# A change to a kernel

A Trainium2 kernel in raw Bass. Each change is traced through the code before it is run; then its result is given, and at the end why.

## The inputs

From the reference program:

~~~python
D_MODEL = 1024
BATCH = 1
SEQ = 256
DEPTH = 2
DEC_BATCH = 1
DEC_SEQ = 512
PAST_LEN = 128
N_MIXERS = 2
D_FF = 2816
FFN_RESIDUAL_WEIGHT = 0.5
CONV_WIDTH = 31
CONV_HALF = CONV_WIDTH // 2
N_HEADS = 8
QK_NOPE_DIM = 128
QK_ROPE_DIM = 64
V_HEAD_DIM = 128
Q_LORA_RANK = 384
KV_LORA_RANK = 256
ROPE_THETA = 10000.0
Q_BLOCK = 128
NORM_EPS = 1e-6
kernel_name = 'hybrid_conformer_mla_encoder'
_drawn_inputs = setup_inputs
def setup_inputs(seed: int = 0) -> dict:
    key = jax.random.key(seed)
    ks = iter(jax.random.split(key, 64))
    def w(shape, fan_in):
        return jax.random.normal(next(ks), shape, jnp.float32) * fan_in ** -0.5
    def g(n):
        return 1.0 + 0.01 * jax.random.normal(next(ks), (n,), jnp.float32)
    def b(n):
        return 0.01 * jax.random.normal(next(ks), (n,), jnp.float32)
    p = {}
    p['x_prompt'] = jax.random.normal(next(ks), (BATCH, SEQ, D_MODEL), jnp.float32)
    p['x_sample'] = jax.random.normal(next(ks), (DEC_BATCH, DEC_SEQ, D_MODEL), jnp.float32)
    def add_ffn(prefix):
        p[prefix + '_pre_g'] = g(D_MODEL)
        p[prefix + '_w_gate'] = w((D_MODEL, D_FF), D_MODEL)
        p[prefix + '_w_up'] = w((D_MODEL, D_FF), D_MODEL)
        p[prefix + '_w_down'] = w((D_FF, D_MODEL), D_FF)
        p[prefix + '_post_g'] = g(D_MODEL)
    add_ffn('l0_ffn1')
    p['l0_mix_pre_g'] = g(D_MODEL)
    p['l0_conv_w_pw1'] = w((D_MODEL, 2 * D_MODEL), D_MODEL)
    p['l0_conv_b_pw1'] = b(2 * D_MODEL)
    p['l0_conv_w_dw'] = w((CONV_WIDTH, D_MODEL), CONV_WIDTH)
    p['l0_conv_b_dw'] = b(D_MODEL)
    p['l0_conv_ln_g'] = g(D_MODEL)
    p['l0_conv_ln_b'] = b(D_MODEL)
    p['l0_conv_w_pw2'] = w((D_MODEL, D_MODEL), D_MODEL)
    p['l0_conv_b_pw2'] = b(D_MODEL)
    p['l0_mix_post_g'] = g(D_MODEL)
    add_ffn('l0_ffn2')
    add_ffn('l1_ffn1')
    p['l1_mix_pre_g'] = g(D_MODEL)
    p['l1_mla_w_dq'] = w((D_MODEL, Q_LORA_RANK), D_MODEL)
    p['l1_mla_q_norm_g'] = g(Q_LORA_RANK)
    p['l1_mla_w_uq'] = w((Q_LORA_RANK, N_HEADS * (QK_NOPE_DIM + QK_ROPE_DIM)), Q_LORA_RANK)
    p['l1_mla_w_dkv'] = w((D_MODEL, KV_LORA_RANK + QK_ROPE_DIM), D_MODEL)
    p['l1_mla_kv_norm_g'] = g(KV_LORA_RANK)
    p['l1_mla_w_uk'] = w((KV_LORA_RANK, N_HEADS * QK_NOPE_DIM), KV_LORA_RANK)
    p['l1_mla_w_uv'] = w((KV_LORA_RANK, N_HEADS * V_HEAD_DIM), KV_LORA_RANK)
    p['l1_mla_w_o'] = w((N_HEADS * V_HEAD_DIM, D_MODEL), N_HEADS * V_HEAD_DIM)
    p['l1_mix_post_g'] = g(D_MODEL)
    add_ffn('l1_ffn2')
    return p
def setup_inputs(seed=0):
    import zlib
    import numpy as np
    out = dict(_drawn_inputs(seed))
    spreads = {}
    factors = {'l0_ffn1_pre_g': 7.749,
     'l0_ffn1_post_g': 8.0,
     'l0_mix_pre_g': 7.321,
     'l0_conv_b_pw1': 4.33,
     'l0_conv_ln_g': 5.233,
     'l0_conv_ln_b': 4.063,
     'l0_mix_post_g': 7.168,
     'l0_ffn2_pre_g': 8.0,
     'l0_ffn2_post_g': 8.0,
     'l1_ffn1_pre_g': 8.0,
     'l1_ffn1_post_g': 8.0,
     'l1_mix_pre_g': 8.0,
     'l1_mla_q_norm_g': 8.0,
     'l1_mla_kv_norm_g': 8.0,
     'l1_mix_post_g': 64.0,
     'l1_ffn2_pre_g': 64.0,
     'l1_ffn2_post_g': 64.0,
     'l0_conv_b_dw': 4.219,
     'l0_conv_b_pw2': 3.575}
    for name, (base, spread) in spreads.items():
        noise = np.random.default_rng([zlib.crc32(name.encode()), seed]).standard_normal(out[name].shape)
        drawn = base * np.exp(spread * noise) if base else spread * noise
        out[name] = __import__('jax').numpy.asarray(drawn.astype(out[name].dtype))
    for name, factor in factors.items():
        out[name] = (out[name] * factor).astype(out[name].dtype)
    return out
~~~

## The kernel

This version passes the check below. Parts that the changes do not touch are left out, as marked.

~~~python
from contextlib import ExitStack
import concourse.bass as bass
from concourse import mybir
F32 = mybir.dt.float32
F32R = mybir.dt.float32r
I32 = mybir.dt.int32
ALU = mybir.AluOpType
ACT = mybir.ActivationFunctionType
AX_X = mybir.AxisListType.X
P = 128
D_MODEL = 1024
KT = D_MODEL // P
D_FF = 2816
PROMPT, SAMPLE = 256, 512
TOK = PROMPT + SAMPLE
TILES = TOK // P
HALF = TOK // 2
WIDE = 512
EPS = 1e-6
SUBS = ("ffn", "conv", "ffn", "ffn", "mla", "ffn")
CHUNKS = D_FF // P
FFN_BLOCKS = ((0, 4), (4, 2), (6, 4), (10, 4), (14, 4), (18, 4))
PLAIN = 4
FFNS = [b for b, kind in enumerate(SUBS) if kind == "ffn"]
# ... lines 25 to 31 stand in the diff
POOLED = [sum(g - 1 for g in POOL_TAPS[:c]) for c in range(9)]
PAD = TAPS // 2
SEG = PROMPT + 2 * PAD
PADDED = SEG + SAMPLE + 2 * PAD
CONV_OUT = PADDED - 2 * PAD
PART = CONV_OUT // 2
# ... lines 38 to 40 left out
Q_RANK, KV_RANK = 384, 256
# ... lines 42 to 45 left out
SCALE = float(NOPE + ROPE) ** -0.5
# ... lines 47 to 54 left out
def factor(b):
    return 0.5 if SUBS[b] == "ffn" else 1.0
# ... lines 57 to 61 left out
def place_units():
    for b, kind in enumerate(SUBS):
# ... lines 64 to 79 left out
        else:
            for c0, n in FFN_BLOCKS:
                for c in range(c0, c0 + n, 2):
                    if c < PLAIN:
# ... lines 84 to 88 left out
                turn = group([("row", b, c, h) for h in range(2) for c in range(c0, c0 + n, 2)], 4,
# ... lines 90 to 97 left out
def blocks(b):
    return FFN_BLOCKS if SUBS[b] == "ffn" else ROW_BLOCKS
def column_unit(b, c):
    return UNIT0[b] + 2 * c if SUBS[b] == "conv" else UNIT["column", b, c, 0]
def row_unit(b, c, h=0):
    if SUBS[b] == "ffn":
        return UNIT["row", b, c // 2 * 2, h]
    return UNIT0[b] + (2 * KT if SUBS[b] == "conv" else 15) + c
# ... lines 106 to 119 left out
SUMS_READY = {i: SUM_STEPS.index((i, "p")) + 1 for i in range(1, 5)}
# ... lines 121 to 126 left out
class Plan:
    def __init__(self):
# ... lines 129 to 131 left out
        self.pairs = {}
        self.lat, self.lat_turn = {}, {}
        self.up_start, self.up_end, self.out_start, self.out_end = [], [], [], []
# ... lines 135 to 141 left out
    def add(self, us, *step):
        self.steps.append(step)
        self.clock += us
# ... lines 145 to 164 left out
def plan():
# ... lines 166 to 180 left out
    def down(b, n, t, h, j):
        c0, nc = blocks(b)[n]
        d = len(s.d)
        s.d[b, n, t, h] = d
        ffn, last = SUBS[b] == "ffn", n == len(blocks(b)) - 1
        s.weights(until=row_unit(b, c0 + nc - 1, 1 if last else h))
        s.add(0.68 * nc, "down", b, n, t, h, j, d)
        if t == TILES - 1 and ffn:
            for c in range(c0, c0 + nc, 2):
                s.free(row_unit(b, c, h), "out", d + 1)
        elif t == TILES - 1 and h == 1:
            for c in range(c0, c0 + nc):
                s.free(row_unit(b, c), "out", d + 1)
        s.weights()
    def products(b, c, g):
        m, u = len(s.pairs), UNIT["pair", b, c, g, 0]
        s.pairs[b, c, g] = m
# ... lines 198 to 200 left out
            for k, last in ((0, 2), (2, 4), (3, 5), (1, 6)):
                if i == last:
                    s.free(u + k, "pair", 7 * m + i + 1)
            if (c, g, i) == (CHUNKS - 2, 1, 3):
                s.add(0, "reload", b)
            s.weights()
# ... lines 207 to 229 stand in the diff
        if SUBS[b] == "ffn" and b > 0:
            s.add(0, "spill", b, t)
    def convolution(b):
        dve = pool = s.clock
        at_d, at_p, inputs = [0, 0], [0, 0], [0]
        tapped, added = {0: 0.0, KT - 1: 0.0}, {}
# ... lines 236 to 240 left out
        def pool_until(clock):
            nonlocal pool
            while pool < clock and at_p[0] < inputs[0]:
# ... lines 244 to 247 left out
                if at_p[1] == POOL_TAPS[c]:
# ... lines 249 to 300 left out
    def opening(b, order):
        for i, (c, half) in enumerate(order):
# ... lines 303 to 305 left out
            if SUBS[b] == "conv" and i == 1:
                middle = [("turn", b, 4)]
            if SUBS[b] == "ffn" and i == 3:
                middle = [("turn", b, 5)] + [("spill", b, 5)] * (b > 0)
            up(b, c, half, middle)
            s.add(0, "take" if SUBS[b] == "ffn" else "glu", b, c, half, s.q[b, c, half])
            if i == 0 and b > 0:
                s.add(0, "pre", b, 5)
            if SUBS[b] == "conv":
# ... lines 315 to 320 left out
    for b, kind in enumerate(SUBS):
# ... lines 322 to 333 left out
        if kind == "ffn":
            first = [(c, half) for half in range(2) for c in range(PLAIN)]
            number_ups(b, first)
            opening(b, first)
            for n, (c0, nc) in enumerate(FFN_BLOCKS):
                for c in range(max(c0, PLAIN), c0 + nc, 2):
                    for g in range(2):
                        products(b, c, g)
                if n < len(FFN_BLOCKS) - 1:
                    for h in range(2):
                        for t in range(TILES):
                            down(b, n, t, h, TILES * h + t)
# ... lines 346 to 348 left out
        elif kind == "conv":
            first = [(c, half) for half in range(2) for c in range(2)]
            rest = [(c, half) for c in range(2, KT) for half in range(2)]
            number_ups(b, first + rest)
            opening(b, first[:2])
            convolution(b)
            s.weights(until=row_unit(b, 7))
# ... lines 356 to 366 stand in the diff
                    s.add(0.9, "stats", t + 4)
            last_down(b)
        else:
            q_parts = iter(range(TILES))
            kv_parts = iter(range(TILES))
            def lat_turn(which, t):
# ... lines 373 to 438 left out
            for t in range(TILES):
                for h in range(2):
                    down(b, 0, t, h, 2 * t + h)
# ... lines 442 to 444 left out
        s.out_end.append(len(s.d))
    return s
def trunk(nc, x_in, weights, vectors, rows, rope_in, ident_in, y_out, x_kept):
    work = plan()
    with ExitStack() as ctx:
        place, spot = [(nc.sbuf_base + 31) // 32 * 32], {}
        def sbuf(name, shape, dt=F32):
# ... lines 452 to 454 left out
            spot[name] = place[0]
            place[0] += (size + 31) // 32 * 32
            return nc.alloc_sbuf_tensor_at(name, shape, dt, offset=spot[name])
        def over(name, shape, offset, dt=F32):
            return nc.alloc_sbuf_tensor_at(name, shape, dt, offset=offset)
        def sem(name):
            return ctx.enter_context(nc.semaphore(name))
        x = sbuf("x", [P, TILES, D_MODEL])
        xn = sbuf("xn", [P, 2, KT, TOK], F32R)
        y = sbuf("y", [P, TILES, D_MODEL])
        hid = sbuf("hid", [P, 2, 4, TOK], F32R)
        w_hi = sbuf("w_hi", [P, RING, D_MODEL], F32R)
        w_stage = sbuf("w_stage", [P, RING, D_MODEL])
        w_lo = over("w_lo", [P, RING, D_MODEL], spot["w_stage"], F32R)
        g_pre = sbuf("g_pre", [P, D_MODEL])
        g_post = sbuf("g_post", [P, D_MODEL])
        act_out = sbuf("act_out", [P, 2, WIDE])
        junk = sbuf("junk", [P, D_MODEL])
# ... lines 473 to 482 left out
        sums = {1: over("sum1", [P, 2, 4, HALF], spare, F32R), 2: over("sum2", [P, 2, 4, HALF], spot["x"], F32R),
                3: over("sum3", [P, 2, 4, HALF], spot["x"] + block_bytes, F32R), 4: xn[:, :, 0:4, 0:HALF]}
        raw_sums = {i: over(f"raw_sum{i}", [P, 2, 4, HALF], at) for i, at in (
            (1, spare), (2, spot["x"]), (3, spot["x"] + block_bytes))}
        raw_sums[4] = over("raw_sum4", [P, 2, KT, TOK], spot["xn"])[:, :, 0:4, 0:HALF]
        first_p, r_sum, u_sum = (over(n, [P, HALF], spare + block_bytes + i * HALF * 4)
# ... lines 489 to 494 stand in the diff
        tap_w = over("tap_w", [P, 2, max(PE_TAPS), P], spare + (2 * CONV_OUT * 4 + 31) // 32 * 32)
        tap_out = [t[:, 0:CONV_OUT] for t in (y[:, 4, :], y[:, 5, :], junk)]
        xh = over("xh", [P, 2, D_MODEL], spare)
        zs = over("zs", [P, 2, KT, P], spare + 2 * D_MODEL * 4)
        lat_tok = over("lat_tok", [P, TILES, Q_RANK + KV_RANK], spare)
        lat = over("lat", [P, 2, LAT, TOK], spot["y"], F32R)
        lat_g = over("lat_g", [P, Q_RANK + KV_RANK], spot["hid"] + 4 * TOK * 4)
        qn = over("qn", [P, 2, 2, TOK], spot["hid"] + 4 * TOK * 4, F32R)
        kn = over("kn", [P, 2, 2, TOK], spot["w_hi"] + 4 * D_MODEL * 4, F32R)
        val = over("val", [P, 2, 2, TILES, VDIM], spot["w_stage"] + 4 * D_MODEL * 4, F32R)
        qr7 = [over("qr7_hi", [P, TOK], spot["g_pre"], F32R), over("qr7_lo", [P, TOK], spot["junk"], F32R)]
        probs = over("probs", [P, 3, SAMPLE], spare)
        pt = [[over("pt0_hi", [P, KEYS, 2 * P], spot["w_hi"] + 7 * D_MODEL * 4, F32R),
               over("pt0_lo", [P, KEYS, 2 * P], spot["w_stage"] + 7 * D_MODEL * 4, F32R)],
              [over("pt1_hi", [P, KEYS, 2 * P], spare + 3 * SAMPLE * 4, F32R),
               over("pt1_lo", [P, KEYS, 2 * P], spare + 3 * SAMPLE * 4 + KEYS * 2 * P * 4, F32R)]]
        assert room >= max(2 * CONV_OUT * 4 + 2 * max(PE_TAPS) * P * 4 + 32, 4 * D_MODEL * 4,
                           TILES * (Q_RANK + KV_RANK) * 4, 3 * SAMPLE * 4 + 2 * KEYS * 2 * P * 4), room
        ps = ctx.enter_context(nc.psum_tensor("ps", [P, 8, WIDE], F32))
        x_loaded = [sem(f"x_loaded{t}") for t in range(TILES)]
# ... lines 515 to 518 left out
        up_full, act_done, prod_done, h_hi, up_done = (
            sem(n) for n in ("up_full", "act_done", "prod_done", "h_hi", "up_done"))
        out_full, y_done, y_sq, y_gain, x_done, x_sq = (
            sem(n) for n in ("out_full", "y_done", "y_sq", "y_gain", "x_done", "x_sq"))
# ... lines 523 to 525 left out
        pair_full, pair_first, pair_sum, gate_done, pair_prod, pair_hi, pair_done = (sem(n) for n in (
            "pair_full", "pair_first", "pair_sum", "gate_done", "pair_prod", "pair_hi", "pair_done"))
# ... lines 528 to 543 left out
        pv_full, o_hi, o_done, stored = sem("pv_full"), sem("o_hi"), sem("o_done"), sem("stored")
        def cols(half):
            return slice(half * HALF, (half + 1) * HALF)
        def toks(t):
            return slice(t * P, (t + 1) * P)
        def half_row(h):
            return slice(h * WIDE, (h + 1) * WIDE)
        def v(name, k):
            return vec[:, VEC[name] + k:VEC[name] + k + 1]
        def norm_no(b, t):
            return b * TILES + t
# ... lines 555 to 558 left out
        def input_block(name, i, k):
            if name[0] == "S":
                return sums[int(name[1])][:, i, k, :]
            return xn[:, i, 4 * (int(name[2]) - 1) + k, cols(2 - int(name[1]))]
        def sum_parts(b, i, part):
            def block(n, j):
                return (sums[n][:, j] if isinstance(n, int) else
                        xn[:, j, 4 * (int(n[1]) - 1):4 * int(n[1]), cols(2 - int(n[0]))]).bitcast(F32)
# ... lines 567 to 578 left out
        def unit_columns(u):
            return WIDE if sum_group(u) == u - 3 else D_MODEL
        def hid_chunk(c):
            return c - max(s for s, _ in FFN_BLOCKS if s <= c)
        def wait_free(engine, u):
            if before(u) is None:
                return
            what, n = work.freed[before(u)]
# ... lines 587 to 598 left out
        def qr(h, i, rows_, cols_):
            return xn[rows_, i, h + 1, cols_] if h + 1 < HEADS else qr7[i][rows_, cols_]
        def own_rows(h):
            return slice(h % 2 * ROPE, (h % 2 + 1) * ROPE)
        def rope_places(t):
            def places(i):
                even = [(xn[0:ROPE, i, 1:8:2, toks(t)], (0, 4))]
                odd = [(xn[ROPE:P, i, 2:7:2, toks(t)], (0, 3)), (qr7[i][ROPE:P, toks(t)].rearrange(
# ... lines 607 to 621 left out
        def _(sp):
            def row(to, n, loaded):
                sp.dma_start(to, rows[n:n + 1, :].broadcast_to([P, D_MODEL])).then_inc(loaded, 16)
            def load(u):
                sp.dma_start(w_stage[:, SLOT[u], :], weights[WHERE[u]]).then_inc(w_loaded[SLOT[u]], 16)
            def load_x(t):
                sp.dma_start(x[:, t, :], x_in[toks(t), :]).then_inc(x_loaded[t], 16)
            load_x(0)
            row(g_pre[:, :], PRE_ROW, pre_loaded)
            sp.dma_start(ident[:, :], ident_in).then_inc(ident_loaded, 16)
# ... lines 632 to 642 left out
            row(g_post[:, :], POST_ROW, post_loaded)
            sp.dma_start(vec[:, :], vectors).then_inc(vec_loaded, 16)
            sp.dma_start(rope[:, :, :, :], rope_in).then_inc(rope_loaded, 16)
            load(6)
            load(7)
            for u in [i for i in range(RING, UNITS) if LOADED[i]]:
                for b, kind in enumerate(SUBS):
                    middle = UNIT0[b] + (KV_UNIT[1] if kind == "mla" else 9)
                    if u == middle and b > 0:
                        sp.wait_ge(y_gain, TILES * b)
                        row(g_post[:, :], POST_ROW + b, post_loaded)
                    if u == middle and kind != "mla" and b + 1 < len(SUBS):
                        sp.wait_ge(xn_ready, TILES * (b + 1))
                        row(g_pre[:, :], PW2_ROW if kind == "conv" else PRE_ROW + b + 1, pre_loaded)
                if u == UNIT0[2]:
                    sp.wait_ge(y_done, work.out_start[1] + 2 * TILES)
                    row(g_pre[:, :], PRE_ROW + 2, pre_loaded)
                if u == UNIT0[4] + LATENT_W:
                    sp.wait_ge(out_full, work.out_end[3])
                    sp.dma_start(lat_g[:, 0:Q_RANK], rows[Q_ROW:Q_ROW + 1, 0:Q_RANK].broadcast_to([P, Q_RANK])
                                 ).then_inc(lat_g_loaded, 16)
                    sp.dma_start(lat_g[:, Q_RANK:], rows[KV_ROW:KV_ROW + 1, 0:KV_RANK].broadcast_to([P, KV_RANK])
                                 ).then_inc(lat_g_loaded, 16)
                wait_free(sp, u)
# ... lines 667 to 676 stand in the diff
            for kind, *at in work.steps:
                if kind == "split":
                    done[0] += 1
                elif kind == "rope_q" and at[0] < 4:
                    done[1] += 4
                if kind == "rope_q" and at[0] < 4:
# ... lines 683 to 703 left out
                elif kind == "sums":
# ... lines 705 to 708 left out
                        wait_free(pool, u + 2 + i)
                    pool.tensor_tensor(t12[:, 0:WIDE], b2[:, 0:WIDE], b1[:, 0:WIDE], ALU.subtract).then_inc(w_sum, 1)
                    pool.wait_ge(w_sum, n + 1)
                    pool.tensor_tensor(t12[:, WIDE:], b2[:, WIDE:], t12[:, 0:WIDE], ALU.subtract).then_inc(w_sum, 1)
                    pool.tensor_tensor(b2[:, 0:WIDE], b2[:, WIDE:], b2[:, 0:WIDE], ALU.subtract).then_inc(w_sum, 1)
                    pool.wait_ge(w_sum, n + 2)
# ... lines 715 to 726 stand in the diff
                        n = PRODUCTS[c] + k
                        pool.wait_ge(product_done, n + 1)
                        if k == 1 and c >= 2:
                            pool.wait_ge(conv_done, c - 1)
                        if k > 1:
                            pool.wait_ge(pool_added, POOLED[c] + k - 1)
                        so_far = tap_out[(n - 1) % 3] if k == 1 else pacc[:, c % 2, :]
                        pool.tensor_tensor(pacc[:, c % 2, :], so_far, tap_out[n % 3], ALU.add).then_inc(pool_added, 1)
                elif kind == "back":
                    t, = at
                    for i in range(2):
                        k = slice(4 * i, 4 * i + 4)
                        pool.wait_ge(ln_hi, 2 * t + i + 1)
                        pool.tensor_tensor(xn[:, 1, k, toks(t)], zs[:, t % 2, k, :], xn[:, 0, k, toks(t)].bitcast(F32),
                                           ALU.subtract).then_inc(ln_done, 1)
        @block.tensor
        def _(pe):
# ... lines 744 to 749 left out
            def unit(u, c0, n):
                return [t[:, SLOT[u], c0:c0 + n] for t in (w_hi, w_lo)]
            def flat(s0, s1, c0, n):
                return [t[:, s0:s1, :].rearrange("p a n -> p (a n)")[:, c0:c0 + n] for t in (w_hi, w_lo)]
            def up(b, c, half, part, q):
                bank, u, r = 2 * (q % 2), column_unit(b, c), q - work.up_start[b]
                if part == 0:
                    pe.wait_ge(w_split, u + 2)
                    pe.wait_ge(turn_done, 2 * norm_no(b, 3 * half + 3))
                    if r < 2:
                        if b > 0:
                            pe.wait_ge(y_done, work.out_end[b - 1] - 4 + 2 * r)
                    else:
                        pe.wait_ge(up_done, q - 1)
                for k in range(4 * part, 4 * part + 4):
                    for g in range(2):
                        mm = mm3(ps[:, bank + g, 0:HALF], unit(u + g, k * P, P), both(xn, k, cols(half)),
# ... lines 767 to 769 left out
            def winograd(b, c, g, i, m):
                u, (a, w) = UNIT["pair", b, c, g, 0], PRODUCTS7[i]
                unit_, column = PAIR_UNIT[w]
                if i == 0:
                    pe.wait_ge(pair_done if g else gate_done, 4 * (m // 2))
                pe.wait_ge(w_split, u + (1, 3, 3, 3, 3, 4, 4)[i])
                if a[0] == "S":
                    pe.wait_ge(sum_step, 16 * FFNS.index(b) + SUMS_READY[int(a[1])])
                if i == 3:
                    pe.wait_ge(pair_first, m + 1)
                elif i == 5 and g:
                    pe.wait_ge(pair_done, 4 * (m // 2) + 1)
# ... lines 782 to 784 left out
                    mm = mm3(ps[:, PAIR_BANKS[g][i % 3], 0:HALF], unit(u + unit_, column * WIDE + k * P, P),
                             [input_block(a, j, k) for j in range(2)], k == 0, k == 3)
                mm.then_inc(pair_full, 1)
            def down(b, n, t, h, j, d):
                c0, nc_ = blocks(b)[n]
                last = n == len(blocks(b)) - 1
# ... lines 791 to 801 stand in the diff
                    pass
                elif SUBS[b] == "conv":
                    pe.wait_ge(ln_done, 2 * t + n + 1)
                else:
                    pe.wait_ge(o_done, 3 * (c0 + nc_ - 1) + t // 2 + 1)
                if not last:
                    if d >= 2:
                        pe.wait_ge(y_done, d - 1)
                elif j < 2:
                    pe.wait_ge(y_done, d - 1)
                elif 4 <= j < 8:
                    pe.wait_ge(y_done, d - 3)
# ... lines 814 to 819 stand in the diff
                        src, w = both(xn, c0 + k, toks(t)), unit(row_unit(b, c0 + k), h * WIDE, WIDE)
                    mm = mm3(ps[:, out_bank(last, j), :], src, w, k == 0, k == nc_ - 1)
                mm.then_inc(out_full, 1)
            def turn(b, t):
                no = norm_no(b, t)
                pe.wait_ge(xn_ready, no + 1)
                for i in range(2):
                    if t in (2, 4) and b > 0:
                        pe.wait_ge(y_done, work.out_end[b - 1] - (2 if t == 2 else 0))
# ... lines 829 to 836 left out
            def taps(c):
                pe.wait_ge(pads, 3 * min(c + 1, CIN_SLOTS))
                pe.wait_ge(up_done, work.q[1, c, 1] + 1)
# ... lines 840 to 842 left out
                else:
                    pe.wait_ge(turn_done, 2 * norm_no(2, 0))
# ... lines 845 to 850 left out
            def stats(t):
# ... lines 852 to 855 left out
                for k in range(KT):
                    mm = pe.transpose(ps[:, base + k // 4, k % 4 * P:(k % 4 + 1) * P], co[:, k, toks(t)], ident[:, :])
                mm.then_inc(ln_full, 1)
            def back(t):
# ... lines 860 to 866 left out
            def latent(which, t, i):
                pe.wait_ge(turn_done, 2 * norm_no(4, t + 1))
                pe.wait_ge(w_split, UNIT0[4] + (3 if which == "q" else 7))
                if i < 4:
                    pe.wait_ge(y_done, work.out_end[3] - 5 + i)
# ... lines 872 to 874 left out
                for k in range(KT):
                    w = flat(0, 3, k * n, n) if which == "q" else flat(4, 8, k * n, n)
                    mm = mm3(ps[:, i % 4, 0:n], both(xn, k, toks(t)), w, k == 0, k == KT - 1)
                mm.then_inc(lat_full, 1)
            def lat_turn(which, t):
                pe.wait_ge(lat_done, work.lat[which, t] + 1)
                if t == 0:
                    pe.wait_ge(turn_done, 2 * norm_no(4, 5))
                else:
                    pe.wait_ge(lat_turned, work.lat_turn[which, t - 1] + 1)
                bank, c0 = (4, 0) if which == "q" else (5, Q_RANK)
                for k in range(3):
                    src = key_tok[t] if c0 + k * P == Q_RANK + KV_RANK else lat_tok[:, t, c0 + k * P:c0 + (k + 1) * P]
                    mm = pe.transpose(ps[:, bank, k * P:(k + 1) * P], src, ident[:, :])
                mm.then_inc(lat_turn_full, 1)
            def rope_q(t):
                pe.wait_ge(lat_turned, work.lat_turn["q", t] + 1)
# ... lines 892 to 896 left out
                for k in range(QT):
                    mm = mm3(ps[:, 2 + t % 2, :], both(lat, k, toks(t)), flat(4, 8, KT * KV_COLS + k * WIDE, WIDE),
# ... lines 899 to 908 left out
            def proj(h, i):
                no, bank, p, e = 6 * h + i, i % 2, h // 2, h % 2 * P
                if no < 2:
                    pe.wait_ge(lat_done, 9 + no)
                    pe.wait_ge(lat_turned, work.lat_turn["q", 3 * no + 2] + 1)
# ... lines 914 to 928 left out
                else:
                    u = UNIT0[4] + KV_UNIT[p]
                    for t in range(4) if i == 4 else range(4, 6):
                        for k in range(KVT):
                            mm = mm3(ps[:, bank, t % 4 * P:(t % 4 + 1) * P], both(lat, QT + k, toks(t)),
                                     unit(u, k * 4 * P + 2 * P + e, P), k == 0, k == KVT - 1)
                mm.then_inc(proj_full, 1)
            def score(n):
# ... lines 937 to 947 left out
                mm3(out, [qn[:, h % 2, i, toks(t)] for i in range(2)],
                    [kn[:, h % 2, i, ks] for i in range(2)], True, False)
                mm3(out, [qr(h, i, slice(0, P), toks(t)) for i in range(2)], [lat[:, i, LAT - 1, ks] for i in range(2)],
# ... lines 951 to 1005 left out
        def _(act):
# ... lines 1007 to 1013 left out
            def up(b, c, half, part, q):
# ... lines 1015 to 1018 left out
                if SUBS[b] == "conv":
                    if q - work.up_start[b] >= 2:
                        act.wait_ge(up_done, q - 1)
# ... lines 1022 to 1025 left out
            def take(b, c, half, q):
                c0 = max(s for s, _ in FFN_BLOCKS if s <= c)
# ... lines 1028 to 1047 left out
            def block_sum(b, n):
                i, part = SUM_STEPS[n]
                if part == "s":
                    act.wait_ge(sum_step, 16 * FFNS.index(b) + n + 1)
                    act.activation(sums[i][:, 0], raw_sums[i][:, 1], ACT.Copy).then_inc(sum_hi, 1)
            def spill(b, t):
                act.wait_ge(xn_ready, norm_no(b, t) + 1)
                act.dma_start(x_kept[toks(t), :], x[:, t, :]).then_inc(spilled, 16)
            def reload(b):
                act.wait_ge(pair_full, 7 * work.pairs[b, CHUNKS - 2, 1] + 4)
                for t in range(TILES):
                    act.dma_start(x[:, t, :], (x_kept if b > 0 else x_in)[toks(t), :]).then_inc(x_loaded[t], 16)
# ... lines 1060 to 1063 left out
            def square(b, t):
                for h in range(2):
                    act.wait_ge(y_done, work.out_end[b] - 2 * (TILES - t) + h + 1)
                    act.wait_ge(*squares[0])
                    squared(act.activation(junk[:, half_row(h)], y[:, t, half_row(h)], ACT.Square,
                                           scale=square_scale(D_MODEL, factor(b)), accum_out=stat[:, 0, t, h:h + 1]),
# ... lines 1070 to 1075 left out
            def enter(t):
                act.wait_ge(x_loaded[t], 16)
# ... lines 1078 to 1081 left out
            def x_square(b, t):
                act.wait_ge(x_done, norm_no(b - 1, t) + 1)
                square_x(b, t)
            def turn(b, t):
                for i in range(2):
                    act.wait_ge(turn_full, 2 * norm_no(b, t) + i + 1)
                    act.activation(xn[:, 0, 4 * i:4 * i + 4, toks(t)], ps[:, turn_bank(t) + i, :].rearrange(
                        "p (a n) -> p a n", a=4), ACT.Copy).then_inc(turn_hi, 1)
            def tap_weights(c):
                if c >= 3:
                    act.wait_ge(taps_full, c - 2)
                for i in range(PE_TAPS[c]):
                    ins = act.activation(tap_w[:, c % 2, i, :], ident[:, :], ACT.Copy,
                                         scale=v("w_dw", c * TAPS + TAPS - PE_TAPS[c] + i))
                ins.then_inc(tap_w_ready, 1)
            def product(c, k):
                n = PRODUCTS[c] + k
                act.wait_ge(up_done, work.q[1, c, 1] + 1)
# ... lines 1100 to 1103 left out
                act.activation(tap_out[n % 3], tap_in(c, DVE_TAPS[c] + k), ACT.Copy,
                               scale=v("w_dw", c * TAPS + DVE_TAPS[c] + k)).then_inc(product_done, 1)
            def back(t):
# ... lines 1107 to 1124 left out
            def lat_turn(which, t):
                k0, bank = (0, 4) if which == "q" else (QT, 5)
                act.wait_ge(lat_turn_full, work.lat_turn[which, t] + 1)
# ... lines 1128 to 1147 left out
            def score(n):
# ... lines 1149 to 1152 left out
                act.activation(probs[:, n % 3, 0:nk], ps[:, 2 + n % 2, 0:nk], ACT.Exp, bias=soft[:, 1, n % 3:n % 3 + 1],
                               scale=SCALE, accum_out=soft[:, 2, n % 3:n % 3 + 1]).then_inc(s_exp, 1)
# ... lines 1155 to 1161 left out
            def value(j):
                act.wait_ge(pv_full, j + 1)
                q0 = j % 3 * 2 * P
                act.activation(xn[:, 0, j // 3, q0:q0 + 2 * P], ps[:, 6 + j % 2, 0:2 * P], ACT.Copy).then_inc(o_hi, 1)
            vec_waited = False
            for kind, *at in work.steps:
                if kind == "up" and SUBS[at[0]] == "conv" and not vec_waited:
# ... lines 1169 to 1184 left out
                elif kind == "square":
                    square(*at)
# ... lines 1187 to 1198 left out
                elif kind == "back":
                    back(*at)
# ... lines 1201 to 1215 left out
        def _(dve):
# ... lines 1217 to 1220 left out
            def inverse_root(c):
                dve.wait_ge(newton, steps[0])
                stepped(dve.tensor_scalar(c[3].bitcast(I32), c[2].bitcast(I32), -0.5, SEED, ALU.mult, ALU.add))
                dve.wait_ge(newton, steps[0])
                stepped(dve.tensor_scalar(c[4], c[3], c[3], c[2], ALU.mult, ALU.mult))
                dve.wait_ge(newton, steps[0])
                stepped(dve.tensor_scalar(c[5], c[4], -10.0 / 3.0, c[4], ALU.add, ALU.mult))
                dve.wait_ge(newton, steps[0])
                stepped(dve.tensor_scalar(c[6], c[5], 5.0, c[3], ALU.add, ALU.mult))
                dve.wait_ge(newton, steps[0])
                stepped(dve.tensor_scalar(c[4], c[6], c[6], c[2], ALU.mult, ALU.mult))
                dve.wait_ge(newton, steps[0])
                stepped(dve.tensor_scalar(c[7], c[4], -64.0 / 3.0, c[6], ALU.add, ALU.mult))
                dve.wait_ge(newton, steps[0])
            def columns(which, t):
                return [stat[:, which, t, i:i + 1] for i in range(8)]
            def take(b, c, half, q):
                c0 = max(s for s, _ in FFN_BLOCKS if s <= c)
                up_ps = ps[:, 2 * (q % 2) + 1, 0:HALF]
                dve.wait_ge(act_done, q + 1)
                dve.tensor_tensor(up_ps, act_out[:, q % 2, 0:HALF], up_ps, ALU.mult).then_inc(prod_done, 1)
                dve.wait_ge(h_hi, ffn_no(b, q) + 1)
                dve.tensor_tensor(hid[:, 1, c - c0, cols(half)], up_ps, hid[:, 0, c - c0, cols(half)].bitcast(F32),
                                  ALU.subtract).then_inc(up_done, 1)
            def winograd(b, c, g, i, m):
# ... lines 1246 to 1252 left out
                def times_gate(o):
                    if g:
                        dve.wait_ge(pair_sum, 7 * m + PAIR_OUT[o][1])
                        dve.wait_ge(gate_done, 4 * no + o + 1)
                        dve.tensor_tensor(out_of(o), gates[o], out_of(o), ALU.mult).then_inc(pair_prod, 1)
                def low(o):
                    if g:
# ... lines 1260 to 1262 left out
                        dve.tensor_tensor(hid[:, 1, at_, cols(half)], out_of(o), hid[:, 0, at_, cols(half)].bitcast(F32),
                                          ALU.subtract).then_inc(pair_done, 1)
# ... lines 1265 to 1294 left out
            def block_sum(b, n):
                i, part = SUM_STEPS[n]
                f = FFNS.index(b)
                if (i, part) == (4, "h"):
                    dve.wait_ge(up_full, work.q[b, PLAIN - 1, 0] + 1)
# ... lines 1300 to 1303 left out
                if part == "p":
                    dve.wait_ge(sum_hi, 4 * f + [k for k, p in SUM_STEPS if p == "s"].index(i) + 1)
                out, one, two, op = sum_parts(b, i, part)
                dve.tensor_tensor(out, one, two, op).then_inc(sum_step, 1)
            def down(b, n, t, h, j, d):
                last = n == len(blocks(b)) - 1
                src, dst = ps[:, out_bank(last, j), :], y[:, t, half_row(h)]
                dve.wait_ge(out_full, d + 1)
                if n > 0:
                    dve.tensor_tensor(dst, dst, src, ALU.add).then_inc(y_done, 1)
                elif SUBS[b] == "conv":
                    dve.wait_ge(pre_loaded, 48)
                    dve.tensor_tensor(dst, src, g_pre[:, half_row(h)], ALU.add).then_inc(y_done, 1)
                else:
                    dve.tensor_copy(dst, src).then_inc(y_done, 1)
            def add_scaled(b, t, r):
                dve.wait_ge(y_gain, norm_no(b, t) + 1)
                if SUBS[b] == "ffn":
                    dve.wait_ge(x_loaded[t], 16 * (FFNS.index(b) + 2))
                dve.scalar_tensor_tensor(x[:, t, :], y[:, t, :], r, x[:, t, :], ALU.mult, ALU.add
                                         ).then_inc(x_done, 1)
            def scale_next(b, t, r):
                if t == 0:
# ... lines 1327 to 1338 stand in the diff
                stepped(dve.tensor_scalar(c[2], c[0], root_eps(), None, ALU.add))
                inverse_root(c)
                scale_next(b, t, c[7])
            def norms(b, t):
                post_c, pre_c = columns(0, t), columns(1, t - 1)
                v_, y0, h_, p_, y1, r_ = (pair[:, t % 2, i, :] for i in range(6))
                dve.wait_ge(y_sq, 2 * norm_no(b, t) + 2)
                stepped(dve.tensor_scalar(v_[:, 0:1], post_c[0], post_c[1], root_eps(factor(b)), ALU.add, ALU.add))
                dve.wait_ge(x_sq, norm_no(b + 1, t - 1) + 1)
                stepped(dve.tensor_scalar(v_[:, 1:2], pre_c[0], root_eps(), None, ALU.add))
                dve.wait_ge(newton, steps[0])
                stepped(dve.tensor_scalar(y0.bitcast(I32), v_.bitcast(I32), -0.5, SEED, ALU.mult, ALU.add))
                dve.wait_ge(newton, steps[0])
                stepped(dve.tensor_tensor(h_, y0, y0, ALU.mult))
                dve.wait_ge(newton, steps[0])
                stepped(dve.tensor_tensor(h_, h_, v_, ALU.mult))
                dve.wait_ge(newton, steps[0])
                stepped(dve.scalar_tensor_tensor(p_, h_, -10.0 / 3.0, h_, ALU.add, ALU.mult))
                dve.wait_ge(newton, steps[0])
                stepped(dve.scalar_tensor_tensor(y1, p_, 5.0, y0, ALU.add, ALU.mult))
                dve.wait_ge(newton, steps[0])
                stepped(dve.tensor_tensor(h_, y1, y1, ALU.mult))
                dve.wait_ge(newton, steps[0])
                stepped(dve.tensor_tensor(h_, h_, v_, ALU.mult))
                dve.wait_ge(newton, steps[0])
                stepped(dve.scalar_tensor_tensor(r_, h_, -64.0 / 3.0, y1, ALU.add, ALU.mult))
                dve.wait_ge(newton, steps[0])
                scale_next(b + 1, t - 1, r_[:, 1:2])
                add_scaled(b, t, r_[:, 0:1])
            def turn(b, t):
                for i in range(2):
                    dve.wait_ge(turn_hi, 2 * norm_no(b, t) + i + 1)
                    dst = [xn[:, j, 4 * i:4 * i + 4, toks(t)] for j in range(2)]
                    dve.tensor_tensor(dst[1], ps[:, turn_bank(t) + i, :].rearrange("p (a n) -> p a n", a=4),
                                      dst[0].bitcast(F32), ALU.subtract).then_inc(turn_done, 1)
            def glu(b, c, half, q):
# ... lines 1375 to 1381 left out
                for f, t, to in spans:
                    ins = dve.scalar_tensor_tensor(cin[:, slot, to:to + t - f], ps[:, 2 * (q % 2), f:t], v("b_pw1", c),
                                                   act_out[:, q % 2, f:t], ALU.add, ALU.mult)
                ins.then_inc(up_done, 1)
            def chain(c, j):
                w = v("w_dw", c * TAPS + j)
                if j == 0:
                    dve.wait_ge(pads, 3 * min(c + 1, CIN_SLOTS))
                    dve.wait_ge(up_done, work.q[1, c, 1] + 1)
                    if c == 0:
                        dve.wait_ge(y_done, work.out_end[0])
# ... lines 1393 to 1397 left out
                if j == 0 and c in (0, KT - 1):
                    ins = dve.tensor_scalar(out, halves(tap_in(c, j)), w, None, ALU.mult)
                else:
                    ins = dve.scalar_tensor_tensor(out, halves(tap_in(c, j)), w, out, ALU.mult, ALU.add)
# ... lines 1402 to 1418 left out
            def stats(t):
                base, c = LN_BANKS[t % 3], columns(0, t)
# ... lines 1421 to 1426 left out
                stepped(dve.tensor_scalar(c[2], c[1], ROOT_GAIN ** 2, root_eps(), ALU.mult, ALU.add))
# ... lines 1428 to 1430 left out
                for i in range(2):
                    dve.tensor_scalar(xh[:, t % 2, half_row(i)], ps[:, base + i, :], c[0], c[7],
                                      ALU.subtract, ALU.mult).then_inc(ln_xh, 1)
# ... lines 1434 to 1437 left out
            def latent(which, t, i):
                q = which == "q"
                n, c, c0 = Q_RANK if q else KV_RANK, columns(0 if q else 1, t), 0 if q else Q_RANK
                src = ps[:, i % 4, :]
                dve.wait_ge(lat_sq, i + 1)
                if not q:
# ... lines 1444 to 1446 left out
                    roped(dve.tensor_tensor(tmp[:, 0:ROPE], k, rope[:, t, 0, :], ALU.mult))
                    roped(dve.tensor_tensor(tmp[:, ROPE:ROPE + at], k[:, at:ROPE], rope[:, t, 1, 0:at], ALU.mult))
                    roped(dve.tensor_tensor(tmp[:, ROPE + at:], k[:, 0:at], rope[:, t, 1, at:], ALU.mult))
# ... lines 1450 to 1453 left out
                ins = dve.scalar_tensor_tensor(lat_tok[:, t, c0:c0 + n], src[:, 0:n], c[7], lat_g[:, c0:c0 + n],
                                               ALU.mult, ALU.mult)
# ... lines 1456 to 1461 left out
            def lat_turn(which, t):
                k0, bank = (0, 4) if which == "q" else (QT, 5)
                dve.wait_ge(lat_hi, work.lat_turn[which, t] + 1)
                dve.tensor_tensor(lat[:, 1, k0:k0 + 3, toks(t)], ps[:, bank, 0:3 * P].rearrange("p (a n) -> p a n", a=3),
                                  lat[:, 0, k0:k0 + 3, toks(t)].bitcast(F32), ALU.subtract).then_inc(lat_turned, 1)
            def rope_q(t):
# ... lines 1468 to 1475 left out
                roped(dve.tensor_tensor(tmp[:, :, 0:at], src[:, :, at:], table(1, 0, at), ALU.mult))
                roped(dve.tensor_tensor(tmp[:, :, at:], src[:, :, 0:at], table(1, at, at), ALU.mult))
                dve.wait_ge(rope_part, parts[0])
                roped(dve.tensor_tensor(src, src, table(0, 0, ROPE), ALU.mult))
# ... lines 1480 to 1499 left out
            def score(n):
# ... lines 1501 to 1504 left out
                dve.tensor_scalar(soft[:, 1, s:s + 1], soft[:, 0, s:s + 1], -SCALE, None, ALU.mult).then_inc(s_nmax, 1)
            def divide(n):
# ... lines 1507 to 1510 left out
                dve.tensor_scalar(probs[:, s, 0:nk], probs[:, s, 0:nk], soft[:, 3, s:s + 1], None,
                                  ALU.mult).then_inc(p_done, 1)
# ... lines 1513 to 1518 left out
            def value(j):
                q0 = j % 3 * 2 * P
                dve.wait_ge(o_hi, j + 1)
                dve.tensor_tensor(xn[:, 1, j // 3, q0:q0 + 2 * P], ps[:, 6 + j % 2, 0:2 * P],
                                  xn[:, 0, j // 3, q0:q0 + 2 * P].bitcast(F32), ALU.subtract).then_inc(o_done, 1)
            waited = [False, False]
            for kind, *at in work.steps:
# ... lines 1526 to 1531 left out
                if kind == "take":
                    take(*at)
                elif kind == "pair":
                    winograd(*at)
                elif kind == "block_sum":
                    block_sum(*at)
                elif kind == "down":
# ... lines 1539 to 1544 stand in the diff
                    norms(*at)
                elif kind == "turn":
                    turn(*at)
                elif kind == "glu":
                    glu(*at)
                elif kind == "chain":
# ... lines 1551 to 1553 left out
                elif kind == "stats":
                    stats(*at)
# ... lines 1556 to 1573 left out
WEIGHT_SETS = (("ffn", "l0_ffn1_"), ("conv", "l0_conv_"), ("ffn", "l0_ffn2_"),
               ("ffn", "l1_ffn1_"), ("mla", "l1_mla_"), ("ffn", "l1_ffn2_"))
PRE = ("l0_ffn1_pre_g", "l0_mix_pre_g", "l0_ffn2_pre_g", "l1_ffn1_pre_g", "l1_mix_pre_g", "l1_ffn2_pre_g")
POST = tuple(n.replace("_pre_", "_post_") for n in PRE)
def kernel(**inputs):
# ... lines 1579 to 1582 left out
    units = np.zeros((sum(LOADED), P, D_MODEL), np.float32)
# ... lines 1584 to 1591 left out
    def columns(w, c):
        put(tiles(w[:, c * P:(c + 1) * P]))
    for kind, pre in WEIGHT_SETS:
        if kind == "ffn":
            gate, up, down = (a[pre + n] for n in ("w_gate", "w_up", "w_down"))
            for c0, n in FFN_BLOCKS:
                for c in range(c0, c0 + n, 2):
                    for part, k in ((gate, 0), (up, 0), (gate, 1), (up, 1)) if c < PLAIN else (
                            (gate, 0), (gate, 1), (up, 0), (up, 1)):
                        columns(part, c + k)
                for h in range(2):
                    for c in range(c0, c0 + n, 2):
                        put(np.concatenate([down[k * P:(k + 1) * P, h * WIDE:(h + 1) * WIDE] for k in (c, c + 1)], 1))
        elif kind == "conv":
            for c in range(KT):
                columns(a[pre + "w_pw1"], c)
                columns(a[pre + "w_pw1"], KT + c)
            for c in range(KT):
                put(a[pre + "w_pw2"][c * P:(c + 1) * P])
        else:
# ... lines 1612 to 1617 left out
            dq = tiles(a[pre + "w_dq"]).reshape(P, 3, D_MODEL)
# ... lines 1619 to 1623 left out
            for i in range(4):
                put(latent[:, i * D_MODEL:(i + 1) * D_MODEL])
# ... lines 1626 to 1639 left out
    rows = np.zeros((ROWS, D_MODEL), np.float32)
# ... lines 1641 to 1656 left out
    out = nc.dram_tensor("y_out", (TOK, D_MODEL), F32, kind="ExternalOutput").ap()
    kept = nc.dram_tensor("x_kept", (TOK, D_MODEL), F32, kind="Internal").ap()
    trunk(nc, *args, out, kept)
    got = np.asarray(run_bass_kernel_spmd(nc, [arrays], core_ids=[0]).results[0]["y_out"])
    return np.ascontiguousarray(got[:PROMPT])[None], np.ascontiguousarray(got[PROMPT:])[None]
~~~

## The check

Each version is built for the chip and then run in the instruction-level simulator with its race detector on. The run must end, and the outputs must be finite and agree with the reference within bounds. A version can fail by a data race, a semaphore race, a deadlock, NaN or inf, wrong values, a read of memory that it has not written, or a refusal by the build. The simulator fills memory that was never written with NaN and refuses most reads of bytes that still belong to an earlier tile.

## Change 1, to the kernel above

~~~diff
--- before.py
+++ after.py
@@ -25,7 +25,7 @@
 ROW_BLOCKS = ((0, 4), (4, 4))
 TAPS = 31
 PE_TAPS = (0, 4, 4, 4, 5, 6, 8, 11)
-POOL_TAPS = (9, 9, 9, 9, 8, 8, 8, 7)
+POOL_TAPS = (9, 9, 9, 9, 8, 8, 8, 10)
 DVE_TAPS = [TAPS - p - g for p, g in zip(PE_TAPS, POOL_TAPS)]
 CHAINED = [sum(DVE_TAPS[:c]) for c in range(9)]
 PRODUCTS = [sum(POOL_TAPS[:c]) for c in range(9)]
@@ -207,23 +207,40 @@
     def last_down(b):
         n = len(blocks(b)) - 1
         more = b + 1 < len(SUBS)
+        if not more:
+            for t in range(TILES + 1):
+                if t >= 1:
+                    if t < TILES:
+                        s.add(0, "gain", b, t - 1)
+                    s.add(0, "root", b, t - 1)
+                if t < TILES:
+                    down(b, n, t, 0, 2 * t)
+                if t == TILES - 1:
+                    s.add(0, "last_gain", b, 0)
+                    s.add(0, "last_gain", b, 1)
+                if t >= 1:
+                    s.add(0, "scale", b, t - 1)
+                if t < TILES:
+                    down(b, n, t, 1, 2 * t + 1)
+                    s.add(0, "square", b, t)
+            return
         for t in range(TILES + 1):
-            if more and t >= 2:
+            if t >= 2:
                 s.add(0, "x_square", b + 1, t - 2)
             if t >= 1:
                 s.add(0, "gain", b, t - 1)
             for h in range(2):
                 if t < TILES:
                     down(b, n, t, h, 2 * t + h)
-                if more and t == TILES - 1 and h == 0:
+                if t == TILES - 1 and h == 0:
                     turn(b + 1, 2)
             if t < TILES:
                 s.add(0, "square", b, t)
-            if more and t >= 2:
+            if t >= 2:
                 s.add(0, "norms", b, t - 1)
-            elif t >= 1:
+            elif t == 1:
                 s.add(0, "post", b, t - 1)
-            if more and t in (3, 4):
+            if t in (3, 4):
                 turn(b + 1, t - 3)
     def turn(b, t):
         s.add(0.9, "turn", b, t)
@@ -356,11 +373,13 @@
             for t in range(3):
                 s.add(0.9, "stats", t)
             s.add(0.9, "back", 0)
-            s.add(0.9, "back", 1)
-            s.add(0.9, "stats", 3)
             for t in range(TILES):
                 for h in range(2):
                     down(b, 0, t, h, 2 * t + h)
+                    if t == 0 and h == 0:
+                        s.add(0.9, "back", 1)
+                if t == 0:
+                    s.add(0.9, "stats", 3)
                 if t + 2 < TILES:
                     s.add(0.9, "back", t + 2)
                 if t + 4 < TILES:
@@ -489,6 +508,7 @@
                                  for i, n in enumerate(("first_p", "r_sum", "u_sum")))
         gates = [act_out[:, 0, 0:HALF], act_out[:, 1, 0:HALF], junk[:, 0:HALF], junk[:, WIDE:WIDE + HALF]]
         assert room >= block_bytes + 3 * HALF * 4, room
+        y_gained = over("y_gained", [P, D_MODEL], spot["xn"])
         cin = over("cin", [P, CIN_SLOTS, D_MODEL], spot["y"])
         co = over("co", [P, KT, TOK], spot["hid"])
         pacc = over("pacc", [P, 2, CONV_OUT], spare)
@@ -667,10 +687,13 @@
                 if u == row_unit(4, 4):
                     row(g_pre[:, :], PRE_ROW + 5, pre_loaded)
                 load(u)
-            for t in range(TILES):
+            for t in range(TILES - 1):
                 sp.wait_ge(x_done, norm_no(5, t) + 1)
                 sp.dma_start(y_out[toks(t), :], x[:, t, :]).then_inc(stored, 16)
-            sp.wait_ge(stored, 16 * TILES)
+            for h in range(2):
+                sp.wait_ge(x_done, norm_no(5, TILES - 1) + 1 + h)
+                sp.dma_start(y_out[toks(TILES - 1), half_row(h)], x[:, TILES - 1, half_row(h)]).then_inc(stored, 16)
+            sp.wait_ge(stored, 16 * (TILES + 1))
         @block.gpsimd
         def _(pool):
             done = [0, 0]
@@ -715,12 +738,17 @@
                     pool.tensor_tensor(t4[:, 0:WIDE], b1[:, WIDE:], t12[:, WIDE:], ALU.subtract).then_inc(w_sum, 1)
                 elif kind == "gain":
                     b, t = at
-                    if t > 0:
+                    if t > 0 and b + 1 < len(SUBS):
                         pool.wait_ge(x_done, norm_no(b, t))
                     pool.wait_ge(y_sq, 2 * norm_no(b, t) + 2)
                     if t == 0:
                         pool.wait_ge(post_loaded, 16 * (b + 1))
                     pool.tensor_tensor(y[:, t, :], y[:, t, :], g_post[:, :], ALU.mult).then_inc(y_gain, 1)
+                elif kind == "last_gain":
+                    b, h = at
+                    pool.wait_ge(y_done, work.out_end[b] - 1 + h)
+                    pool.tensor_tensor(y_gained[:, half_row(h)], y[:, TILES - 1, half_row(h)], g_post[:, half_row(h)],
+                                       ALU.mult).then_inc(y_gain, 1)
                 elif kind == "product":
                     c, k = at
                     if k > 0:
@@ -791,11 +819,6 @@
                 if SUBS[b] == "ffn":
                     if t == 0 and (h == 0 or not last):
                         pe.wait_ge(w_split, row_unit(b, c0 + nc_ - 1, 1 if last else h) + 1)
-                    if t in (0, 3) and h == 0:
-                        if n == 0:
-                            pe.wait_ge(up_done, work.q[b, PLAIN - 1, t // 3] + 1)
-                        else:
-                            pe.wait_ge(pair_done, 4 * (work.pairs[b, c0 + nc_ - 2, 1] // 2) + (3 if t == 0 else 4))
                 elif j == 0:
                     pe.wait_ge(w_split, row_unit(b, c0 + nc_ - 1) + 1)
                 if SUBS[b] == "ffn":
@@ -814,6 +837,11 @@
                 elif j >= 10:
                     pe.wait_ge(y_done, d - 5)
                 for k in range(nc_):
+                    if SUBS[b] == "ffn" and t in (0, 3) and h == 0:
+                        if n == 0:
+                            pe.wait_ge(up_done, work.q[b, k, t // 3] + 1)
+                        elif k % 2 == 0:
+                            pe.wait_ge(pair_done, 4 * (work.pairs[b, c0 + k, 1] // 2) + (3 if t == 0 else 4))
                     if SUBS[b] == "ffn":
                         src, w = both(hid, k, toks(t)), unit(row_unit(b, c0 + k, h), k % 2 * WIDE, WIDE)
                     else:
@@ -1327,12 +1355,23 @@
                     dve.wait_ge(pre_loaded, 16 * (b + 1 + (b > 1)))
                 dve.scalar_tensor_tensor(y[:, t, :], x[:, t, :], r, g_pre[:, :], ALU.mult, ALU.mult
                                          ).then_inc(xn_ready, 1)
-            def post(b, t):
+            def root(b, t):
                 c = columns(0, t)
                 dve.wait_ge(y_sq, 2 * norm_no(b, t) + 2)
                 stepped(dve.tensor_scalar(c[2], c[0], c[1], root_eps(factor(b)), ALU.add, ALU.add))
                 inverse_root(c)
-                add_scaled(b, t, c[7])
+            def scale(b, t):
+                r = columns(0, t)[7]
+                if t < TILES - 1:
+                    add_scaled(b, t, r)
+                    return
+                for h in range(2):
+                    dve.wait_ge(y_gain, norm_no(b, t) + 1 + h)
+                    dve.scalar_tensor_tensor(x[:, t, half_row(h)], y_gained[:, half_row(h)], r, x[:, t, half_row(h)],
+                                             ALU.mult, ALU.add).then_inc(x_done, 1)
+            def post(b, t):
+                root(b, t)
+                add_scaled(b, t, columns(0, t)[7])
             def pre(b, t):
                 c = columns(1, t)
                 dve.wait_ge(x_sq, norm_no(b, t) + 1)
@@ -1539,6 +1578,10 @@
                     down(*at)
                 elif kind == "post":
                     post(*at)
+                elif kind == "root":
+                    root(*at)
+                elif kind == "scale":
+                    scale(*at)
                 elif kind == "pre":
                     pre(*at)
                 elif kind == "norms":
~~~

### Trace

1. The diff, in order.
- `POOL_TAPS[7]` goes 7 → 10. This alters `DVE_TAPS`, `CHAINED`, `PRODUCTS` and `POOLED`.
- `last_down` gets a separate schedule for the last block, b = 5, with steps "root", "scale" and "last_gain".
- In the conv block, "back" 1 and "stats" 3 move in between the first downs.
- `y_gained` [P, 1024] F32 is laid over the start of `xn`.
- SP stores tiles 0..4 whole and tile 5 as two halves. The waits are on `x_done` and `stored`.
- Pool "gain" loses its `x_done` wait for b = 5. Pool "last_gain" is new (`y_done`, `y_gain`).
- PE `down`: the single `up_done`/`pair_done` wait moves inside the k loop, one per chunk or pair.
- DVE: `post` is split into `root` and `scale`, and `scale` has a two-half path for tile 5. Dispatch lines are added.

2. Taps. For c = 7 the split is 11 PE + 10 Pool + 10 DVE = 31. PE starts at `TAPS - PE_TAPS[c]` = 20, ACT covers 10..19, DVE covers 0..9, so each tap is used once. `max(PE_TAPS)` is still 11, so `tap_w` keeps its size. Pool waits use the recomputed tables (`PRODUCTS[c] + k`, `POOLED[c] + k - 1`). ACT's slot wait for `tap_out` is left out; nothing printed depends on the old 7.

3. `last_down` for b < 5. With `more` true, the old guards reduce to `t >= 2` for norms and `t == 1` for post. That is the same sequence as before.

4. Conv order. Steps now run back 0, down(0,0), back 1, down(0,1), stats 3, back 2, stats 4, down(1,0). PE down for t = 0, n = 0 waits `ln_done` ≥ 1, which Pool's back 0 raises. For t = 1 it waits 3, from back 1, which still precedes it. Could stats 3 overwrite `xh[:, 1]` before back 1 reads it? Back 1 still comes before stats 3 in the steps. Could down(0,0) overwrite `cin`, which lies over `y`? Stats 0 already consumes every channel of `co`, so the taps have read `cin`. PE's bank waits in `stats` and `back` are left out. No step waits on a later one in the printed lines.

5. PE `down` waits, n = 0. At t = 0, k = 0..3 wait `up_done` for q[b, k, 0]; at t = 3 for q[b, k, 1]. Chunk k of `hid` is read right after its own wait. The old wait on the last chunk also covered banks: could down's first matmul now meet a turn's bank? The ups of half 1 precede it on PE and wait `turn_done` at `2 * norm_no(b, 6)`, so every turn has been read out of PSUM.

6. PE `down` waits, n > 0. Block (18, 4): k = 0 waits pair 18, k = 2 waits pair 20, each with +3 at t = 0 or +4 at t = 3. Keys `c0 + k` are 18 and 20, both present. For (4, 2) only k = 0 fires. The last pair's threshold equals the old final one, and chunks 1 and 3 share their pair's wait. In the last block could j = 0 now write a bank a pair still uses? j = 0 takes the `y_done` d - 1 wait, which frees an output bank. j = 2 comes after all k waits of j = 0. That matches the old protection for the later banks; `out_bank` itself is left out.

7. `y_gained` is 4096 bytes at the start of `xn`: block k = 0 (3072 bytes) and the first 1024 bytes of k = 1. Are there live readers? Pool waits `y_done` ≥ out_end - 1, reached by down(5,0), d = out_end - 2. That DVE add waits `out_full` from PE, whose matmuls complete in program order, so all winograd reads of `xn` and `sums[4]` are finished. The h = 1 wait is out_end, from down(5,1). Both halves are written before `scale` reads them. Pool operands are all SBUF, so legal.

8. `y_gain` counts. Gains 0..4 of b = 5 take it to norm_no(5,4) + 1 = 35; the last gains make 36 and 37. `scale` for t = 5 waits 36 + h. ACT's square of tile 5 only reads `y`, and last_gain writes elsewhere, so no conflict.

9. Cycle check at t = 5: Pool runs gain 4, then last_gain 0 and 1; DVE runs root 4, down(5,0), scale 4, down(5,1). Scale 4 needs y_gain 35, from gain 4, which needs only square 4. Last_gain 1 needs down(5,1), which does not need it. No cycle. Dropping the `x_done` wait from gain leaves y[t] ordered by `y_sq`; gain touches no `x`.

10. `x_done` and stores. Scales 0..4 bring it to 35, halves 36 and 37. SP waits norm_no(5,5) + 1 + h = 36 + h. Seven stores of 16 match `16 * (TILES + 1)` = 112.

11. `root` leaves its result in `columns(0, t)[7]`, one column set per tile. `inverse_root` ends with a `newton` wait, so the scalar is visible in `scale` later.

12. Reads of `x` in `scale`. For t < 5, `add_scaled` keeps `dve.wait_ge(x_loaded[t], 16 * (FFNS.index(b) + 2))`, which is 80 for b = 5. For t = 5 the new path waits only `y_gain`, then reads and writes `x[:, t, half_row(h)]`. Who wrote x tile 5? In this block ACT's `reload` issues `act.dma_start(x[:, t, :], ...).then_inc(x_loaded[t], 16)` for t = 0..5, since `sums[2]` and `sums[3]` overlay `x`. Old `post` for tile 5 went through `add_scaled`, so it had the wait; the new branch lost it.

13. Does anything else order that DMA before the read? `y_gain` traces back to `y_done` and PE, none of which consumes `x_loaded[5]`. ACT's `square` reads `y`, and `enter`'s wait is for 16 only. Scale 4's wait is on `x_loaded[4]`, a different semaphore. The Trainium skill's DMA page says two DMAs, even on one queue, are not ordered in completion; only the full semaphore increment shows the data has landed. So neither tile 4's completion nor ACT's issue order covers tile 5. No printed line closes it.

14. Weighing: the other hunks close on the lines quoted. The unordered pair, reload DMA write of x[:, 5, :] against the DVE read-modify-write in `scale`, exists on every schedule even though the load would normally land long before. Values would then likely be right, so the race detector should be what fails it. The forecast is a data race.

Verdict before the run: it fails with a data race (chance of passing: 9 in 100).

### Result

The version failed with a data race.

~~~text
RaceCondition: Single-core race (core 0)
READ(x_49) without proper synchronization with prior op WRITE(x_49) that updates x_loaded5 to 80, but this READ only waited on x_loaded5 >= 64. The prior op is SDMA packets on HWDGE queue of Activation (qActDynamicHW) engines 0,1,2,3,4,5,6,7,8,9,10,11,12,13,14,15 (#41 on engine 0).
Prior Instruction I-23064 : ACT DMACopy out=[dt.float32@x_49_set+5120:[[6144, 128], [1, 1024]]] in=[dt.float32@x_kept_set+655360:[[1024, 128], [1, 1024]]] queue=qActDynamicHW mode=Copy oob_is_err=True cce_op=AluOpType.bypass single_packet=False ant_dge_precooked=True  update:S[x_loaded5]+=16
Current Instruction I-28648 : DVE TensorScalarPtr wait:S[y_gain]>=36 out=[dt.float32@x_49_set+5120:[[6144, 128], [1, 512]]] in=[dt.float32@y_gained_77_set:[[1024, 128], [1, 512]], dt.float32@stat_63_set+47:[[96, 128], [1, 1]], dt.float32@x_49_set+5120:[[6144, 128], [1, 512]]] op0=AluOpType.mult reverse0=False op1=AluOpType.add reverse1=False apply_transpose=False is_tensor_scalar_addr=False is_scalar_tensor_tensor=True is_tensor_tensor_scan=False negate_second_output=False  update:S[x_done]++1
~~~

## Trying a fix

Steps 12 and 13 found this fault: the DVE read of `x` in the half-row branch of `scale` waits only `y_gain` >= 36, while ACT's `reload` write of tile 5 takes `x_loaded5` to 80; DVE had waited it only to 64. `add_scaled` holds the missing wait, so the branch needs the same one.

~~~diff
--- before.py
+++ after.py
@@ -1366,4 +1366,5 @@
                     add_scaled(b, t, r)
                     return
+                dve.wait_ge(x_loaded[t], 16 * (FFNS.index(b) + 2))
                 for h in range(2):
                     dve.wait_ge(y_gain, norm_no(b, t) + 1 + h)
~~~

For b = 5 `FFNS.index(b)` is 3, so the new wait asks for 80, the full count that the message names, before either half of tile 5 is read or written. The reload does not depend on this scale, so no cycle arises. The remaining risk is a second race that the first one hid, in `y_gained` over `xn`, the moved `back` and `stats` steps or the per-chunk PE waits; the trace closed these on printed lines. Chance of passing: 82 in 100.

The patched version passed the check.

The run confirms that the one added wait cures the fault: DVE now waits for tile 5's full reload. Nothing of the change is given up, and no other printed line needs the same mend. The forecast's "the trace closed these on printed lines" is false: steps 4 and 6 name left-out bank waits and `out_bank`. The patched version was not run on a chip.

## Why change 1 failed

The rule comes from the Trainium skill's DMA page: only the full semaphore increment shows that a DMA's data has landed. Before the change, tile 5 went through `add_scaled`, whose `x_loaded[t]` wait stood in front of the read of `x`. On a chip the hazard is real, but the reload is issued well before the last downs, so it likely lands in time (not run).

The trace in hindsight. The forecast was right, and for the right cause. Steps 12 and 13 decided it: the lost wait of 80, and the finding that `x_loaded[4]` is a separate semaphore.

Recounted: `y_gain` 36 and 37, `x_done` 36 and 37, `stored` 7 × 16 = 112, taps 11 + 10 + 10 = 31, and `y_gained` 4096 = 3072 + 1024 bytes.

The patched version differs from the failing one by one wait, so its run settles, for the simulator, the doubts about `y_gained` over `xn`, the chunk-wise waits in `down`, the moved "back" 1 and the larger Pool share, all taken together. Steps 2, 4 and 6 rested partly on left-out lines (ACT's `tap_out` slot wait, bank waits in `stats` and `back`, `out_bank`) and said so.

To carry over. When a change splits a tile off from a shared helper such as `add_scaled`, list every wait inside that helper and, on the new path, find each again or find what else gives the same order. Here a DMA reload of the accumulated operand needs its own tile's completion semaphore at the full count.
